# A change to a kernel

A Trainium2 kernel in raw Bass. Each change is traced through the code before it is run; then its result is given, and at the end why.

## The inputs

From the reference program:

~~~python
D_MODEL = 1024
BATCH = 1
SEQ = 512
DEPTH = 1
MEM_LEN = 256
HEAD_DIM = 64
ATTN_WIDTH = D_MODEL // 2
N_Q_HEADS = ATTN_WIDTH // HEAD_DIM
N_KV_HEADS = N_Q_HEADS // 4
Q_PER_KV = N_Q_HEADS // N_KV_HEADS
WINDOW = 128
BLOCK = 128
CONV_CH = D_MODEL // 4
CONV_WIDTH = 31
MEM_WIDTH = D_MODEL // 4
N_MEM_HEADS = MEM_WIDTH // HEAD_DIM
MIX_WIDTH = ATTN_WIDTH + CONV_CH + MEM_WIDTH
ROPE_THETA = 500000.0
ROPE_DIM = HEAD_DIM // 4
D_FF = 256 * math.ceil(8 * D_MODEL / 3 / 256)
EPS = 1e-6
Q_COLS = N_Q_HEADS * HEAD_DIM
KV_COLS = N_KV_HEADS * HEAD_DIM
GLU_COLS = 2 * CONV_CH
MQ_COLS = N_MEM_HEADS * HEAD_DIM
IN_COLS = Q_COLS + 2 * KV_COLS + GLU_COLS + MQ_COLS
SPLITS = [Q_COLS, Q_COLS + KV_COLS, Q_COLS + 2 * KV_COLS, Q_COLS + 2 * KV_COLS + GLU_COLS]
DEPTH_2 = 2
N_MIXERS = 2
N_HEADS = 16
N_KV_HEADS_2 = 4
GROUP = N_HEADS // N_KV_HEADS_2
IDX_HEADS = 8
IDX_DIM = 64
TOPK_MAX = 256
Q_BLOCK = 128
ROPE_THETA_2 = 10000.0
CONV_WIDTH_2 = 3
NORM_EPS = 1e-6
def setup_inputs(seed=0):
    out = dict(first_inputs(seed))
    for name, value in second_inputs(seed + 1).items():
        if name != "x":
            out[name + "_2"] = value
    return out
def setup_inputs(seed=0):
    import zlib
    import numpy as np
    out = dict(_drawn_inputs(seed))
    spreads = {}
    factors = {'g_q': 7.972,
     'g_k': 7.877,
     'sinks': 64.0,
     'b_dw': 3.859,
     'g_conv_ln': 2.918,
     'b_conv_ln': 8.0,
     'g_mem': 8.0,
     'g_mq': 8.0,
     'g_mk': 8.0,
     'norm1_g_2': 4.602,
     'norm2_g_2': 7.299,
     'attn_q_norm_g_2': 8.0,
     'attn_k_norm_g_2': 8.0,
     'idx_k_ln_g_2': 8.0,
     'idx_k_ln_b_2': 8.0}
    for name, (base, spread) in spreads.items():
        noise = np.random.default_rng([zlib.crc32(name.encode()), seed]).standard_normal(out[name].shape)
        drawn = base * np.exp(spread * noise) if base else spread * noise
        out[name] = __import__('jax').numpy.asarray(drawn.astype(out[name].dtype))
    for name, factor in factors.items():
        out[name] = (out[name] * factor).astype(out[name].dtype)
    return out
~~~

## The kernel

This version passes the check below. Parts that the changes do not touch are left out, as marked.

~~~python
from contextlib import ExitStack
import math
import numpy as np
import concourse.bass as bass
from concourse import mybir
ALU = mybir.AluOpType
ACT = mybir.ActivationFunctionType
F32 = mybir.dt.float32
F32R = mybir.dt.float32r
BF16 = mybir.dt.bfloat16
I32 = mybir.dt.int32
AX_X = mybir.AxisListType.X
P = 128
T = 512
D = 1024
KC = D // P
FF = 2816
FC = FF // P
M = 256
TT = T // P
MT = M // P
HD = 64
HV = HD + 1
RING = 4
LEAD = 3
WT = KC * P
DOWN_CUTS = (0, 6, 12, 17, 22)
UP_JOBS = 2 * FC
DOWN_JOBS = 4 * KC
ADA = 512
ADA_STEPS = 2 * 6 * D // ADA
ADA_PER_FFN = 8
# ... lines 33 to 62 left out
        self.sem, self.keys, self.given = sem, list(keys), 0
# ... lines 64 to 69 left out
def build(nc, A, out):
    ctx = ExitStack()
    with ctx:
        def sem(name):
            return ctx.enter_context(nc.semaphore(name))
        def keep(name, cols, dt=F32):
            return ctx.enter_context(nc.sbuf_tensor(name, [P, cols], dt))
        x = keep("x", KC * T)
        h_hi = keep("h_hi", KC * T, F32R)
        h_lo = keep("h_lo", KC * T, F32R)
        w_raw = keep("w_raw", RING * WT)
        w_hi = keep("w_hi", RING * WT, F32R)
        w_lo = keep("w_lo", RING * WT, F32R)
        tmp = keep("tmp", 4 * T)
        ssum = keep("ssum", T)
        ada_raw = keep("ada_raw", 2 * 2 * ADA)
        ada_sum = keep("ada_sum", ADA)
        ps = ctx.enter_context(nc.psum_tensor("ps", [P, 8 * T], F32))
        def stage_memory(wanted):
            with ExitStack() as s:
                return [s.enter_context(nc.sbuf_tensor(n, [P, c], dt)) for n, c, dt in wanted]
        hid_hi, hid_lo = stage_memory([("hid_hi", FC * T, F32R), ("hid_lo", FC * T, F32R)])
# ... lines 92 to 99 left out
        _, outA_lo, outA_hi = stage_memory([("under_outA", 4 * P, F32), ("outA_lo", KC * T, F32R), ("outA_hi", KC * T, F32R)])
        (matsB, _, qB, kB, vB, qi, ki, _, dmask, score, relu, pB, pTB, qnB, hsB, hrB, ropB, kraw,
         ident16B, mask16B, qscB, qnsB, osbB) = \
            stage_memory([
# ... lines 104 to 106 left out
                ("pTB", 4 * T, F32), ("qnB", 2 * T, F32), ("hsB", 2 * T, F32), ("hrB", T, F32), ("ropB", 2 * T, F32),
                ("kraw", T, F32), ("ident16B", P, BF16), ("mask16B", 2 * P, BF16), ("qscB", 64, F32), ("qnsB", 64, F32),
# ... lines 109 to 114 stand in the diff
        keep("stage_room", 2 * FC * T)
        ones = keep("ones", P)
        cols = keep("cols", NCOLS)
        modc = keep("modc", 2 * 6 * KC)
# ... lines 119 to 126 left out
        small = keep("small", 4 * 12)
        top8 = keep("top8", 8)
        shifted = keep("shifted", 8)
        qstd = keep("qstd", 8 * 8)
# ... lines 131 to 136 stand in the diff
        tab_one, tab_two, tab_sin, tab_cos = (ada_raw[:, n * T:(n + 1) * T] for n in range(4))
        def bank(n):
            return ps[:, n * T:(n + 1) * T]
        def chunk(t, k, width=T):
            return t[:, k * width:(k + 1) * width]
# ... lines 142 to 144 left out
        def f32(ap):
            return ap.bitcast(F32)
# ... lines 147 to 151 left out
        TILES_A = ["g0", "a0", "kA", "g1", "a1", "vA", "qA0", "qA1", "qA2", "qA3", "mq0", "mq1",
                   "mk0", "mk1", "mv0", "mv1"]
        TILES_B = ["ki", "wi", "qi0", "qi1", "qi2", "qi3", "vB0", "vB1", "kB0", "kB1"] + [f"qB{t}" for t in range(8)]
        first_job, at = {}, 0
# ... lines 156 to 167 left out
        w_in = [sem(f"w_in{s}") for s in range(RING)]
        w_hi_done = sem("w_hi_done")
        w_lo_done = sem("w_lo_done")
        job_done = sem("job_done")
        silu_done = sem("silu_done")
        hid_done = sem("hid_done")
        hid_hi_done = sem("hid_hi_done")
        hid_lo_done = sem("hid_lo_done")
# ... lines 176 to 206 left out
        y_lo_done = sem("y_lo_done")
        out_done = sem("out_done")
# ... lines 209 to 214 stand in the diff
        SPREAD_AT = {n: (0, 2) if n else (1, 0) for n in RAW}
        SHIFTED = range(3, 7)
        def ada_from(n):
            return 2 if n == 0 else 1
# ... lines 219 to 304 left out
        PAIRS = PAIRS_A + PAIRS_B
# ... lines 306 to 408 left out
        def after(eng, marks, key):
            eng.wait_ge(marks.sem, marks.value[key])
# ... lines 411 to 416 stand in the diff
            def load(first, i, step, src):
                slot, width = first % RING, src.shape[-1]
                sp.wait_ge(w_lo_done, i * step + (first + 1))
                sp.dma_start(w_raw[:, slot * WT:slot * WT + width], src).then_inc(w_in[slot], 16)
# ... lines 421 to 424 left out
            def ffn(n):
                J = first_job[f"ffn{n}"]
                if n:
                    for s in range(4):
                        up_tile(n, 0, s)
# ... lines 430 to 436 stand in the diff
                             .rearrange("a p n -> (a p) n"))
            def project(stage, count):
                J = first_job[stage]
                with sp.Fori(0, count // 4) as i:
                    for s in range(4):
                        load(J + s, i, 4, tile_of(WEIGHTS[stage], i * 4 + s))
            sp.dma_start(cols[:, :], A["cols"]).then_inc(consts_in, 16)
# ... lines 444 to 451 left out
            def swap_halves(t):
# ... lines 453 to 464 left out
                half = 8 if t in TILES_A else HD // 2
# ... lines 466 to 494 left out
        def _(pool):
# ... lines 496 to 518 left out
            def split(first):
                slot = first % RING
                pool.wait_ge(w_hi_done, first + 1)
                pool.wait_ge(w_lo_done, first + RING)
                for half in range(2):
                    at = slot * WT + half * WT // 2
                    low = pool.tensor_tensor(w_lo[:, at:at + WT // 2], w_raw[:, at:at + WT // 2],
                                             f32(w_hi[:, at:at + WT // 2]), ALU.subtract)
                low.then_inc(w_lo_done, 1)
# ... lines 528 to 608 left out
        def _(pe):
# ... lines 610 to 622 left out
            def moving(k, lo=0, width=T):
                return h_hi[:, k * T + lo:k * T + lo + width], h_lo[:, k * T + lo:k * T + lo + width]
# ... lines 625 to 640 left out
            def first_two(js, n, pairs=1):
# ... lines 642 to 649 left out
                for pair in range(pairs):
                    last = pair == pairs - 1
# ... lines 652 to 666 left out
            def ffn(n):
                J = first_job[f"ffn{n}"]
                N = 2 * n
                def up(i, first=False, normed_first=None):
                    if first:
                        first_two(J, N, RAW_PAIRS.get(N, 1))
                    if normed_first == 0:
                        pe.wait_ge(hid_done, i * 2 + (n * FC + 1))
                        take(J + 1, i)
                        for k in range(KC):
                            pe.wait_ge(h_lo_done, N * KC + k + 1)
                            for s in range(2):
                                mm = product(None, bank(s), [(weights(J + s, k), moving(k))], k == 0, k == KC - 1)
                                if k == KC - 1:
                                    mm.then_inc(job_done, 1)
                    for s in range(2 * RAW_PAIRS.get(N, 1) if first else 2 if normed_first == 0 else 0, 4):
                        if s % 2 == 0:
                            pe.wait_ge(hid_done, i * 2 + (n * FC + s // 2 + 1))
                        take(J + s, i)
# ... lines 686 to 695 stand in the diff
                        take(js, i, 8)
                        c0, c1 = DOWN_CUTS[part], DOWN_CUTS[part + 1]
                        product(None, bank(4 + tile),
                                [(weights(js, c - c0), (chunk(hid_hi, c), chunk(hid_lo, c))) for c in range(c0, c1)],
                                part == 0, part == 3).then_inc(job_done, 1)
# ... lines 701 to 709 stand in the diff
                with pe.Fori(0, KC // 4) as i:
                    for s in range(4):
# ... lines 712 to 747 left out
            def tile_job(tiles, stage, m, n_norm, between):
# ... lines 749 to 752 left out
                dest = tile_bank(t)
# ... lines 754 to 1066 left out
        def _(act):
            def split(first, i, step):
                slot = first % RING
                act.wait_ge(w_in[slot], i * (16 * step // RING) + 16 * (first // RING + 1))
                act.wait_ge(job_done, i * step + (first + 1))
                act.activation(chunk(w_hi, slot, WT), chunk(w_raw, slot, WT), ACT.Copy).then_inc(w_hi_done, 1)
            def lead(first, i=0, step=4):
                if first + LEAD < JOBS or step > 4:
                    split(first + LEAD, i, step)
# ... lines 1076 to 1083 left out
            def norm(n, shift):
# ... lines 1085 to 1093 left out
                if n == 0:
                    for early in range(RING, RING + 2):
                        split(RAW[n] + early, 0, 4)
                for k in range(KC):
                    act.wait_ge(normed, KC * n + k + 1)
                    if k < KC - 1:
# ... lines 1100 to 1106 stand in the diff
                        act.activation(ada_sum[:, :], ada_sum[:, :], ACT.Silu).then_inc(silu_done, 1)
            def tables(which, sign):
                after(act, g_misc, (which, "clamp"))
                act.activation(tab_sin, tab_one, ACT.Sin, scale=sign).then_inc(a_misc.at((which, "sin")), 1)
                act.activation(tab_two, tab_one, ACT.Abs).then_inc(a_misc.at((which, "abs")), 1)
                after(act, a_misc, (which, "abs"))
                act.activation(tab_cos, tab_two, ACT.Sin, bias=tiny[:, 1:2], scale=-1.0)\
                    .then_inc(a_misc.at((which, "cos")), 1)
# ... lines 1115 to 1121 stand in the diff
                                lead(J + 3, i)
                        elif not (first and s == 0):
# ... lines 1124 to 1129 stand in the diff
                            act.wait_ge(gate_scaled, n + 2 if n else u + 1)
                            if n < 2:
                                act.activation(chunk(tmp, u), chunk(tmp, u), ACT.Silu).then_inc(silu_done, 1)
                            else:
                                act.activation(chunk(tmp, u), chunk(tmp, u), ACT.Silu, bias=shift_out(2 * n, 0))\
                                    .then_inc(silu_done, 1)
                        elif s % 2 == 0:
                            act.wait_ge(job_done, i * 4 + (J + s + 1 + RING))
                            act.wait_ge(hid_done, i * 2 + (F + 1))
                            act.activation(chunk(tmp, u), bank(s), ACT.Silu).then_inc(silu_done, 1)
                        else:
# ... lines 1141 to 1156 stand in the diff
                    tables(("tabA", "tabB")[n], col(("sign_a", "sign_b")[n]))
                if n < 3:
# ... lines 1159 to 1165 stand in the diff
                J = first_job[stage]
                with act.Fori(0, KC // 4) as i:
# ... lines 1168 to 1205 left out
            def query_std(which, count):
                mine = [QUERIES[which == "B"].index(t) for t in TURNED_SQUARES if t[1] == which]
                first, last = 2 * TT * mine[0], 2 * TT * (mine[-1] + 1)
# ... lines 1209 to 1213 left out
                act.activation(qstd[:, last:count], bank(4 if which == "B" else 7)[:, last:count], ACT.Sqrt, bias=tiny[:, 0:1],
                               scale=1.0 / HD).then_inc(a_misc.at("std" + which), 1)
# ... lines 1216 to 1414 left out
        def _(dve):
            def split(first, i=0, step=4):
                slot = first % RING
                dve.wait_ge(w_hi_done, i * step + (first + 1))
                dve.tensor_tensor(chunk(w_lo, slot, WT), chunk(w_raw, slot, WT), f32(chunk(w_hi, slot, WT)),
                                  ALU.subtract).then_inc(w_lo_done, 1)
            def lead(first, i=0, step=4):
                if first + LEAD < JOBS or step > 4:
                    split(first + LEAD, i, step)
# ... lines 1424 to 1431 left out
            def update_x(r, j, b, gates, job, i, step):
                dve.wait_ge(job_done, i * step + (job + 1 + RING))
                here = x[:, bass.ds(j * T, T)]
                dve.scalar_tensor_tensor(here, bank(b), gates[:, bass.ds(j, 1)], here, ALU.mult, ALU.add)\
                    .then_inc(x_done, 1)
# ... lines 1437 to 1441 left out
            def shift_through(n, q):
                job, acc = RAW[n] + q, shift_sum(n, q)
# ... lines 1444 to 1453 left out
            def norm(n, gain, shift):
# ... lines 1455 to 1464 left out
                rstd, ring = bank(6), 3
                if n == 0:
                    ring = 2
                    dve.tensor_copy(ssum[:, :], rstd).then_inc(rstd_kept, 1)
                    dve.wait_ge(rstd_kept, 1)
                    dve.wait_ge(job_done, 2 + RING)
                    dve.tensor_tensor(ada_sum[:, :], bank(0), ssum[:, :], ALU.mult).then_inc(gate_scaled, 1)
                    dve.tensor_tensor(chunk(tmp, 2), bank(1), ssum[:, :], ALU.mult).then_inc(up_scaled, 1)
                for k in range(KC + 1):
# ... lines 1474 to 1480 stand in the diff
                        dve.wait_ge(silu_done, 1)
# ... lines 1482 to 1488 stand in the diff
                    dve.tensor_copy(ssum[:, :], rstd).then_inc(rstd_kept, 1)
                    dve.wait_ge(rstd_kept, n + 1)
                if n in SHIFTED:
                    after(dve, p_misc, f"shift{n}")
                    for s in range(2):
                        width = shift_sum(n, s).shape[-1]
# ... lines 1495 to 1500 stand in the diff
                                         col(g, 0, KC), ALU.add, ALU.mult).then_inc(d_misc.at(f"geff{n}"), 1)
            def ffn(n, gain, shift, gates, next_gain=None):
                norm(2 * n, gain, shift)
# ... lines 1504 to 1526 left out
                def ada_total(a):
                    dve.wait_ge(ada_back_in, a * 64 + 64)
                    dve.tensor_reduce(ada_four[:, :], ada_back.rearrange("p (b q) -> p q b", q=4), AX_X, ALU.add)\
                        .then_inc(ada_four_done, 1)
# ... lines 1531 to 1544 stand in the diff
                            if totals and s == 3:
                                ada_total(i + (n * ADA_PER_FFN - ada_from(n) - 1))
# ... lines 1547 to 1568 left out
                        elif s % 2:
                            dve.wait_ge(job_done, i * 4 + (J + s + 1 + RING))
                            dve.wait_ge(silu_done, i * 2 + (n * FC + u + 1))
                            dve.wait_ge(hid_lo_done, i * 2 + (n * FC + u + 1))
                            dve.tensor_tensor(chunk(tmp, 2 + u), chunk(tmp, u), bank(s), ALU.mult)\
                                .then_inc(hid_done, 1)
# ... lines 1575 to 1587 stand in the diff
                                sum_x(2 * n + 1, i * 2 + t, t)
                            if next_gain is not None:
# ... lines 1590 to 1596 stand in the diff
                    up(ada_from(n), True)
# ... lines 1598 to 1605 stand in the diff
                    gains(2 * n - 2, f"n1_{n - 1}", 6 * n - 5, 12 * n)
                    gains(2 * n - 1, f"n2_{n - 1}", 6 * n - 2, 12 * n)
# ... lines 1608 to 1614 stand in the diff
                J = first_job[stage]
                clear_sum(r)
                for i in range(KC // 4):
                    for s in range(4):
                        if stage == "outC" or i * 4 + s + LEAD >= KC:
                            if i * 4 + s + LEAD == KC:
                                dve.wait_ge(w_lo_done, J + KC + RING)
# ... lines 1622 to 1667 left out
            def pair_max(pair, qns):
                n, q = keys_of(pair), query_column(pair)
                top_, shift = small2(0, pair), small2(1, pair)
# ... lines 1671 to 1693 left out
            def keep_turned(pair, pT, width):
                X = PAIRS.index(pair)
# ... lines 1696 to 2014 left out
    for n, (gate, up, down, l) in enumerate(ffns):
# ... lines 2016 to 2053 left out
~~~

## The check

Each version is built for the chip and then run in the instruction-level simulator with its race detector on. The run must end, and the outputs must be finite and agree with the reference within bounds. A version can fail by a data race, a semaphore race, a deadlock, NaN or inf, wrong values, a read of memory that it has not written, or a refusal by the build. The simulator fills memory that was never written with NaN and refuses most reads of bytes that still belong to an earlier tile.

## Change 1, to the kernel above

~~~diff
--- before.py
+++ after.py
@@ -109,6 +109,9 @@
                 ("osbB", 4 * P, F32)])
         _, ada_turned = stage_memory([("under_turned", 42 * T, F32), ("ada_turned", ADA, F32)])
         _, raw2_hi, raw2_lo = stage_memory([("under_raw2", 28 * T, F32), ("raw2_hi", KC * T, F32R), ("raw2_lo", KC * T, F32R)])
+        _, t_hi, t_lo = stage_memory([("under_t", 6 * T, F32), ("t_hi", 8 * T, F32R), ("t_lo", 8 * T, F32R)])
+        _, hid_whole = stage_memory([("under_hid", FC * T, F32), ("hid_whole", FC * T, F32)])
+        _, t_sum, h_whole = stage_memory([("under_sums", (FC + 10) * T, F32), ("t_sum", 4 * T, F32), ("h_whole", KC * T, F32)])
         zc, _, c_sb, tap, y_hi, y_lo = stage_memory([
             ("zc", 2 * (PAD_B + T), F32), ("roomC", 508, F32), ("c_sb", 2 * T, F32), ("tap", 2 * T, F32), ("y_hi", KC * T, F32R),
             ("y_lo", KC * T, F32R)])
@@ -131,6 +134,7 @@
         qinv = keep("qinv", 8 * 8)
         wi = keep("wi", TT * 8)
         spare = keep("spare", 1)
+        shift_gap = keep("shift_gap", KC // 2)
         ada_four = keep("ada_four", ADA // P)
         ada_room = nc.dram_tensor("ada_room", (P, 4 * TT), F32).ap()
         ada_part, ada_back = wi[:, 0:4 * TT], wi[:, 4 * TT:8 * TT]
@@ -209,6 +213,19 @@
         swaps_cleared = sem("swaps_cleared")
         pos_in = sem("pos_in")
         prep = sem("prep")
+        t_sum_done = sem("t_sum_done")
+        t_hi_done = sem("t_hi_done")
+        t_lo_done = sem("t_lo_done")
+        shift_gap_done = sem("shift_gap_done")
+        w_sum_done = sem("w_sum_done")
+        first_hi_done = sem("first_hi_done")
+        first_lo_done = sem("first_lo_done")
+        third_hi_done = sem("third_hi_done")
+        third_lo_done = sem("third_lo_done")
+        part_done = sem("part_done")
+        part_kept = sem("part_kept")
+        up_sum_done = sem("up_sum_done")
+        gate_sum_done = sem("gate_sum_done")
         RAW = {n: first_job[stage] for n, stage in enumerate(("ffn0", "mixA", "ffn1", "mixB", "ffn2", "mixC", "ffn3"))}
         RAW_PAIRS = {n: 2 if n == 0 else 1 for n in RAW}
         TOTAL_AT = {n: (0, 1) if n else (0, KC - 2) for n in RAW}
@@ -411,6 +428,54 @@
         def after_nth(eng, marks, n):
             if n >= 0:
                 eng.wait_ge(marks.sem, n + 1)
+        HT = T // 2
+        HW = WT // 2
+        UNIT0 = 4
+        UNITS = FC - UNIT0
+        SEVEN = (3,)
+        PART = {"A11": 1, "A12": 2, "S2": 3, "S1": 4, "S3": 5}
+        KEPT = {"A11": 1, "S2": 2, "S1": 3, "S3": 4}
+        W_SUM = {"S3": 1, "S1": 2, "S2": 3, "S4": 4}
+        def unit_job(n, u):
+            return first_job[f"ffn{n}"] + 2 * u
+        def nth_unit(n, u):
+            return UNITS * SEVEN.index(n) + u - UNIT0
+        def half_of(n, name):
+            slot = {"A11": 0, "A12": 0, "S3": 1, "S2": 2, "S4": 2, "S1": 3, "A22": 3}[name]
+            at = ((first_job[f"ffn{n}"] + slot) % RING) * WT
+            return at + (HW if name in ("A12", "S4", "A22") else 0)
+        def raw_half(n, u, which):
+            slot = (unit_job(n, u) + which // 2) % RING
+            return w_raw[:, slot * WT + (which % 2) * HW:slot * WT + (which % 2 + 1) * HW]
+        def raw_arrived(eng, n, u, i, which):
+            job = unit_job(n, u) + which
+            eng.wait_ge(w_in[job % RING], i * 16 + 16 * (job // RING + 1))
+        def unit_bank(u, what):
+            at = {"a": (0, 2), "b": (1, 3), "c": (4, 5), "e": (6, 7)}[what][u % 2]
+            return ps[:, at * T:at * T + HT]
+        def two_banks(first, second):
+            return ps.rearrange("p (h t) -> p h t", t=T)[:, first:second + 1:second - first, 0:HT]
+        def gate_banks(u):
+            return two_banks(*((1, 4), (3, 5))[u % 2])
+        def up_banks(u):
+            return two_banks(*((0, 6), (2, 7))[u % 2])
+        def gate_sum(u):
+            return chunk(tmp, u % 2)
+        def kept_part(u, name):
+            if name in ("A11", "S2"):
+                at = (u % 2) * T + (HT if name == "S2" else 0)
+            else:
+                at = 2 * T + (HT if name == "S1" else 0)
+            return tmp[:, at:at + HT]
+        def sum_room(n):
+            return ada_raw[:, 0:HW]
+        def t_place(t, k):
+            return t[:, k * WT:(k + 1) * WT]
+        def t_room(k, f=None):
+            at = (k % 2) * WT
+            return t_sum[:, at:at + WT] if f is None else t_sum[:, at + f * HT:at + (f + 1) * HT]
+        def fresh(n, k, ring):
+            return chunk(h_whole, k) if n % 2 == 0 and n // 2 in SEVEN else chunk(tmp, k % ring)
         block = ctx.enter_context(nc.Block())
         @block.sync
         def _(sp):
@@ -430,7 +495,10 @@
                 with sp.Fori(1, FC // 2) as i:
                     for s in range(4):
                         up_tile(n, i, s)
-                with sp.Fori(0, KC) as j:
+                if n in SEVEN:
+                    for s in range(8):
+                        load(J + UP_JOBS + s, 0, 4, A[f"down{n}"][s % 2, :, DOWN_CUTS[s // 2] * P:DOWN_CUTS[s // 2 + 1] * P])
+                with sp.Fori(2 if n in SEVEN else 0, KC) as j:
                     for s in range(4):
                         load(J + UP_JOBS + s, j, 4,
                              A[f"down{n}"][bass.ds(j, 1), :, DOWN_CUTS[s] * P:DOWN_CUTS[s + 1] * P]
@@ -686,10 +754,46 @@
                         ready = (lambda k: pe.wait_ge(h_lo_done, N * KC + k + 1)) if s == normed_first else None
                         product(ready, bank(s), [(weights(J + s, k), moving(k)) for k in range(KC)], True, True)\
                             .then_inc(job_done, 1)
-                def down(i):
+                def half_product(dest, name, moving_of, first, last):
+                    at = half_of(n, name)
+                    for c in range(KC // 2):
+                        cut = slice(at + c * P, at + (c + 1) * P)
+                        m_hi, m_lo = moving_of(c)
+                        pe.matmul(dest, w_hi[:, cut], m_hi, start=first and c == 0, stop=False, skip_group_check=not first)
+                        pe.matmul(dest, w_hi[:, cut], m_lo, start=False, stop=False, skip_group_check=not first)
+                        mm = pe.matmul(dest, w_lo[:, cut], m_hi, start=False, stop=c == KC // 2 - 1, skip_group_check=not first)
+                    return mm
+                def t_moving(f):
+                    return lambda k: (t_hi[:, k * WT + f * HT:k * WT + (f + 1) * HT],
+                                      t_lo[:, k * WT + f * HT:k * WT + (f + 1) * HT])
+                def h_moving(row, half):
+                    return lambda k: moving(row * (KC // 2) + k, half * HT, HT)
+                def unit(i, e):
+                    u = UNIT0 + e
+                    m, F, g = nth_unit(n, u), n * FC + u, unit_job(n, u)
+                    a, b, c = (unit_bank(u, what) for what in "abc")
+                    pe.wait_ge(hid_done, i * 2 + (F + 1))
+                    pe.wait_ge(first_lo_done, i * 2 + (m + 1))
+                    half_product(a, "A11", h_moving(0, 0), True, False).then_inc(part_done, 1)
+                    half_product(b, "A12", h_moving(1, 0), True, True).then_inc(part_done, 1)
+                    pe.wait_ge(w_lo_done, i * 4 + (g + 1 + RING))
+                    pe.wait_ge(part_kept, i * 8 + (4 * m + KEPT["A11"]))
+                    half_product(a, "S2", t_moving(1), False, False).then_inc(part_done, 1)
+                    pe.wait_ge(w_lo_done, i * 4 + (g + 2 + RING))
+                    half_product(c, "S1", t_moving(0), True, False).then_inc(part_done, 1)
+                    pe.wait_ge(third_lo_done, i * 2 + (m + 1))
+                    pe.wait_ge(part_kept, i * 8 + (4 * m + KEPT["S2"]))
+                    half_product(a, "S3", t_moving(2), False, False).then_inc(part_done, 1)
+                    pe.wait_ge(part_kept, i * 8 + (4 * m + KEPT["S1"]))
+                    half_product(c, "S4", h_moving(1, 1), False, True).then_inc(job_done, 1)
+                    pe.wait_ge(part_kept, i * 8 + (4 * m + KEPT["S3"]))
+                    half_product(a, "A22", t_moving(3), False, True).then_inc(job_done, 1)
+                def down(i, by_parts=False):
                     for s in range(8):
-                        tile, part = s // 4, s % 4
+                        tile, part = (s % 2, s // 2) if by_parts else (s // 4, s % 4)
                         js = J + UP_JOBS + s
+                        if by_parts and part == 0:
+                            pe.wait_ge(hid_done, n * FC + FC - 2 + tile + 3)
                         pe.wait_ge(hid_lo_done, n * FC + DOWN_CUTS[part + 1] + 2)
                         if part == 0:
                             pe.wait_ge(x_done, i * 2 + (8 * (2 * n + 1) + tile - 1))
@@ -701,9 +805,17 @@
                 up(0, True, 2)
                 if n == 0:
                     up(1, False, 0)
-                with pe.Fori(2 if n == 0 else 1, FC // 2) as i:
-                    up(i)
-                with pe.Fori(0, KC // 2) as i:
+                if n in SEVEN:
+                    up(1)
+                    pe.wait_ge(t_lo_done, KC // 2 * (SEVEN.index(n) + 1))
+                    with pe.Fori(0, UNITS // 2) as i:
+                        for e in range(2):
+                            unit(i, e)
+                    down(0, True)
+                else:
+                    with pe.Fori(2 if n == 0 else 1, FC // 2) as i:
+                        up(i)
+                with pe.Fori(1 if n in SEVEN else 0, KC // 2) as i:
                     down(i)
             def project(stage, r, ready_sem, ready, hi, lo):
                 J = first_job[stage]
@@ -1100,7 +1212,7 @@
                         act.wait_ge(raw_read, (KC - 1) * n + k + 1)
                     else:
                         act.wait_ge(job_done, RAW[n] + 2 * RAW_PAIRS[n] + RING)
-                    act.activation(chunk(h_hi, k), chunk(tmp, k % (2 if n == 0 else 3)), ACT.Identity, bias=shift[:, k:k + 1])\
+                    act.activation(chunk(h_hi, k), fresh(n, k, 2 if n == 0 else 3), ACT.Identity, bias=shift[:, k:k + 1])\
                         .then_inc(h_hi_done, 1)
                     if n == 0 and k == 1:
                         act.wait_ge(gate_scaled, 1)
@@ -1115,7 +1227,7 @@
             def ffn(n, shift, next_gain=None):
                 norm(2 * n, shift)
                 J = first_job[f"ffn{n}"]
-                def up(i, first=False):
+                def up(i, first=False, others=False):
                     for s in range(4):
                         if first and n == 0:
                             if s == 0:
@@ -1124,6 +1236,8 @@
                             lead(J + s, i)
                         u = s // 2
                         F = n * FC + u
+                        if others and s >= 2:
+                            t_high(s - 2)
                         if first and s == 0 and n == 0:
                             pass
                         elif first and s % 2 == 0 and u < RAW_PAIRS.get(2 * n, 0):
@@ -1141,16 +1255,117 @@
                             act.wait_ge(hid_done, i * 2 + (F + 3))
                             act.activation(hid_hi[:, bass.ds(i * (2 * T) + u * T, T)], chunk(tmp, 2 + u), ACT.Copy)\
                                 .then_inc(hid_hi_done, 1)
-                def down(i, last):
+                def hidden_high(u, i=0):
+                    act.wait_ge(hid_done, i * 2 + (n * FC + u + 3))
+                    act.activation(hid_hi[:, bass.ds(i * (2 * T) + u * T, T)],
+                                   (hid_whole if u >= UNIT0 else tmp)[:, (u if u >= UNIT0 else 2 + u % 2) * T:
+                                                                      (u + 1 if u >= UNIT0 else 3 + u % 2) * T], ACT.Copy)\
+                        .then_inc(hid_hi_done, 1)
+                def gate_silu(u):
+                    act.wait_ge(job_done, unit_job(n, u) + 1 + RING)
+                    act.wait_ge(hid_done, n * FC + u + 1)
+                    act.activation(chunk(tmp, u % 2), bank(2 * (u % 2)), ACT.Silu).then_inc(silu_done, 1)
+                def t_high(k):
+                    act.wait_ge(t_sum_done, 4 * (KC // 2 * SEVEN.index(n) + k + 1))
+                    act.activation(t_place(t_hi, k), t_room(k), ACT.Copy, scale=-1.0).then_inc(t_hi_done, 1)
+                def first_high_of(u, i, e):
+                    raw_arrived(act, n, u, i * 2, 0)
+                    if u == UNIT0 and e is None:
+                        act.wait_ge(job_done, unit_job(n, u) + 1)
+                    else:
+                        act.wait_ge(part_done, i * 10 + (5 * nth_unit(n, u - 1) + PART["A12"]))
+                    at = half_of(n, "A11")
+                    act.activation(w_hi[:, at:at + WT], w_raw[:, (unit_job(n, u) % RING) * WT:(unit_job(n, u) % RING + 1) * WT],
+                                   ACT.Copy).then_inc(first_hi_done, 1)
+                def third_high_of(u, i, e):
+                    act.wait_ge(w_sum_done, i * 8 + (4 * nth_unit(n, u) + W_SUM["S3"]))
+                    if u == UNIT0 and e is None:
+                        act.wait_ge(job_done, unit_job(n, u) + 2)
+                    else:
+                        act.wait_ge(part_done, i * 10 + (5 * nth_unit(n, u - 1) + PART["S3"]))
+                    at = half_of(n, "S3")
+                    act.activation(w_hi[:, at:at + HW], sum_room(n), ACT.Copy).then_inc(third_hi_done, 1)
+                def second_high_of(u, i, which):
+                    act.wait_ge(w_sum_done, i * 8 + (4 * nth_unit(n, u) + W_SUM[("S4", "S1")[which]]))
+                    act.wait_ge(job_done, i * 4 + (unit_job(n, u - 1) + 1 + which + RING))
+                    at, slot = half_of(n, ("S2", "S1")[which]), (unit_job(n, u) + which) % RING
+                    act.activation(w_hi[:, at:at + WT], w_raw[:, slot * WT:(slot + 1) * WT], ACT.Copy).then_inc(w_hi_done, 1)
+                def keep_part(i, u, name):
+                    m = nth_unit(n, u)
+                    act.wait_ge(part_done, i * 10 + (5 * m + PART[name]))
+                    if name == "A11":
+                        act.wait_ge(hid_done, i * 2 + (n * FC + u + 1))
+                    if name == "S1":
+                        act.wait_ge(hid_done, i * 2 + (n * FC + u + 2))
+                    act.activation(kept_part(u, name), unit_bank(u, "c" if name == "S1" else "a"), ACT.Copy)\
+                        .then_inc(part_kept, 1)
+                def unit(i, e, last=False):
+                    u = UNIT0 + e
+                    v = u + 1
+                    keep_part(i, u, "A11")
+                    if last:
+                        hidden_high(UNIT0)
+                        early_down(0)
+                    else:
+                        first_high_of(v, i, e)
+                    keep_part(i, u, "S2")
+                    keep_part(i, u, "S1")
+                    keep_part(i, u, "S3")
+                    if last:
+                        early_down(1)
+                        early_down(2)
+                    else:
+                        third_high_of(v, i, e)
+                        second_high_of(v, i, 0)
+                    act.wait_ge(gate_sum_done, i * 2 + (nth_unit(n, u) + 1))
+                    act.activation(gate_sum(u), gate_sum(u), ACT.Silu).then_inc(silu_done, 1)
+                    if not last:
+                        second_high_of(v, i, 1)
+                def early_down(s):
+                    job, m = J + UP_JOBS + s, nth_unit(n, FC - 1)
+                    slot = job % RING
+                    act.wait_ge(w_in[slot], 16 * (job // RING + 1))
+                    if s < 2:
+                        act.wait_ge(part_done, 5 * m + PART[("A12", "S3")[s]])
+                    else:
+                        act.wait_ge(job_done, job + 1)
+                    act.activation(chunk(w_hi, slot, WT), chunk(w_raw, slot, WT), ACT.Copy).then_inc(w_hi_done, 1)
+                def units():
+                    up(0, True, others=True)
+                    lead(J + 4)
+                    t_high(2)
+                    gate_silu(2)
+                    t_high(3)
+                    first_high_of(UNIT0, 0, None)
+                    hidden_high(2)
+                    third_high_of(UNIT0, 0, None)
+                    gate_silu(3)
+                    second_high_of(UNIT0, 0, 0)
+                    hidden_high(3)
+                    second_high_of(UNIT0, 0, 1)
+                    with act.Fori(0, UNITS // 2 - 1) as i:
+                        for e in range(2):
+                            unit(i, e)
+                    unit(UNITS // 2 - 1, 0)
+                    unit(UNITS // 2 - 1, 1, last=True)
+                def down(i, last, by_parts=False):
                     for s in range(8):
                         if not (last and s >= 8 - LEAD):
                             split(J + UP_JOBS + s + LEAD, i, 8)
+                        if by_parts and s < 4:
+                            for u in range(UNIT0 + 1 if s == 0 else UNIT0 + 2 + 4 * s, UNIT0 + 6 + 4 * s):
+                                if (s, u) == (0, UNIT0 + 1):
+                                    act.wait_ge(job_done, J + UP_JOBS + RING)
+                                hidden_high(u)
                         if s % 4 == 3 and n < 3:
                             square_x(2 * n + 1, i * 2 + s // 4, s // 4)
                             raw_high(i * 2 + s // 4, next_gain)
-                up(0, True)
-                with act.Fori(1, FC // 2) as i:
-                    up(i)
+                if n in SEVEN:
+                    units()
+                else:
+                    up(0, True)
+                    with act.Fori(1, FC // 2) as i:
+                        up(i)
                 if n in (1, 2):
                     after(act, d_misc, f"geff{2 * n - 1}")
                 if n < 2:
@@ -1159,7 +1374,8 @@
                     with act.Fori(0, KC // 2) as i:
                         down(i, False)
                 else:
-                    with act.Fori(0, KC // 2 - 1) as i:
+                    down(0, False, by_parts=True)
+                    with act.Fori(1, KC // 2 - 1) as i:
                         down(i, False)
                     down(KC // 2 - 1, True)
             def project(stage, r, next_gain):
@@ -1474,7 +1690,7 @@
                     if k < KC:
                         if k >= ring:
                             dve.wait_ge(h_lo_done, KC * n + k - ring + 1)
-                        dve.scalar_tensor_tensor(chunk(tmp, k % ring), chunk(x, k), gain[:, k:k + 1], rstd,
+                        dve.scalar_tensor_tensor(fresh(n, k, ring), chunk(x, k), gain[:, k:k + 1], rstd,
                                                  ALU.mult, ALU.mult).then_inc(normed, 1)
                     if n == 0 and k == 3:
                         dve.wait_ge(up_scaled, 1)
@@ -1482,7 +1698,7 @@
                         dve.tensor_tensor(chunk(tmp, 2), ada_sum[:, :], chunk(tmp, 2), ALU.mult).then_inc(hid_done, 1)
                     if k:
                         dve.wait_ge(h_hi_done, KC * n + k)
-                        dve.scalar_tensor_tensor(chunk(h_lo, k - 1), chunk(tmp, (k - 1) % ring), shift[:, k - 1:k],
+                        dve.scalar_tensor_tensor(chunk(h_lo, k - 1), fresh(n, k - 1, ring), shift[:, k - 1:k],
                                                  f32(chunk(h_hi, k - 1)), ALU.add, ALU.subtract)\
                             .then_inc(h_lo_done, 1)
                 if n:
@@ -1495,6 +1711,10 @@
                         copied = dve.tensor_copy(shift_out(n, s)[0:width, :],
                                                  bank(7)[0:width, 8 + 2 * (n - 3) + s:9 + 2 * (n - 3) + s])
                     copied.then_inc(d_misc.at(f"shift{n}"), 1)
+                if n % 2 == 0 and n // 2 in SEVEN:
+                    dve.tensor_tensor(shift_gap[:, :], shift[:, 0:KC // 2], shift[:, KC // 2:KC], ALU.subtract)\
+                        .then_inc(shift_gap_done, 1)
+                    dve.wait_ge(shift_gap_done, SEVEN.index(n // 2) + 1)
             def gains(n, g, scale_at, need):
                 dve.wait_ge(ada_done, need + 1)
                 dve.scalar_tensor_tensor(geff[:, n * KC:(n + 1) * KC], modc[:, scale_at * KC:(scale_at + 1) * KC], 1.0,
@@ -1531,14 +1751,20 @@
                     dve.wait_ge(ada_four_done, a + 1)
                     dve.tensor_tensor(modc[:, bass.ds(a * 4, 4)], ada_four[:, :],
                                       cols[:, bass.ds(a * 4 + COLS["ada_b"][0], 4)], ALU.add).then_inc(ada_done, 1)
-                def up(i, modulation, first=False, totals=False):
+                def up(i, modulation, first=False, totals=False, others=False):
                     for s in range(4):
+                        if others and s == 2:
+                            t_sums(0)
                         if first and n == 0:
                             if s == 0:
                                 lead(J + 3, i)
                         elif not (first and s == 0):
                             lead(J + s, i)
                         u = s // 2
+                        if others and s >= 2:
+                            t_low(s - 2)
+                            if s == 2:
+                                t_sums(1)
                         if modulation:
                             for k in range(2 * s, 2 * s + 2):
                                 modulate(i + (n * ADA_PER_FFN - ada_from(n)), k)
@@ -1575,13 +1801,130 @@
                             hidden_low(i, u)
                     if modulation:
                         ada_partial(i + (n * ADA_PER_FFN - ada_from(n)))
-                def down(i, last):
+                def t_sums(k):
+                    first, near, far = 4 * (KC // 2 * SEVEN.index(n) + k), chunk(h_whole, k), chunk(h_whole, k + KC // 2)
+                    low, up_shift = slice(0, HT), shift[:, k + KC // 2:k + KC // 2 + 1]
+                    high = slice(HT, T)
+                    dve.tensor_tensor(t_room(k, 0), near[:, high], near[:, low], ALU.subtract).then_inc(t_sum_done, 1)
+                    dve.scalar_tensor_tensor(t_room(k, 2), near[:, high], shift_gap[:, k:k + 1], far[:, high],
+                                             ALU.add, ALU.subtract).then_inc(t_sum_done, 1)
+                    dve.wait_ge(t_sum_done, first + 1)
+                    dve.scalar_tensor_tensor(t_room(k, 1), far[:, high], up_shift, t_room(k, 0),
+                                             ALU.add, ALU.subtract).then_inc(t_sum_done, 1)
+                    dve.wait_ge(t_sum_done, first + 3)
+                    dve.scalar_tensor_tensor(t_room(k, 3), far[:, low], up_shift, t_room(k, 1),
+                                             ALU.add, ALU.subtract).then_inc(t_sum_done, 1)
+                def t_low(k):
+                    dve.wait_ge(t_hi_done, KC // 2 * SEVEN.index(n) + k + 1)
+                    dve.scalar_tensor_tensor(t_place(t_lo, k), t_room(k), -1.0, f32(t_place(t_hi, k)),
+                                             ALU.mult, ALU.subtract).then_inc(t_lo_done, 1)
+                def third_sum(u, i):
+                    raw_arrived(dve, n, u, i * 2, 0)
+                    raw_arrived(dve, n, u, i * 2, 1)
+                    dve.tensor_tensor(sum_room(n), raw_half(n, u, 0), raw_half(n, u, 2), ALU.add).then_inc(w_sum_done, 1)
+                def first_sum(u, i):
+                    dve.wait_ge(w_sum_done, i * 8 + (4 * nth_unit(n, u) + W_SUM["S3"]))
+                    dve.tensor_tensor(raw_half(n, u, 2), raw_half(n, u, 2), raw_half(n, u, 3), ALU.add).then_inc(w_sum_done, 1)
+                def second_sum(u, i):
+                    dve.wait_ge(first_lo_done, i * 2 + (nth_unit(n, u) + 1))
+                    dve.wait_ge(w_sum_done, i * 8 + (4 * nth_unit(n, u) + W_SUM["S1"]))
+                    dve.tensor_tensor(raw_half(n, u, 0), raw_half(n, u, 0), raw_half(n, u, 2), ALU.add).then_inc(w_sum_done, 1)
+                def fourth_sum(u, i):
+                    dve.wait_ge(w_sum_done, i * 8 + (4 * nth_unit(n, u) + W_SUM["S2"]))
+                    dve.tensor_tensor(raw_half(n, u, 1), raw_half(n, u, 1), raw_half(n, u, 0), ALU.add).then_inc(w_sum_done, 1)
+                def first_low_of(u, i):
+                    at, slot = half_of(n, "A11"), unit_job(n, u) % RING
+                    dve.wait_ge(first_hi_done, i * 2 + (nth_unit(n, u) + 1))
+                    dve.tensor_tensor(w_lo[:, at:at + WT], chunk(w_raw, slot, WT), f32(w_hi[:, at:at + WT]),
+                                      ALU.subtract).then_inc(first_lo_done, 1)
+                def third_low_of(u, i):
+                    at = half_of(n, "S3")
+                    dve.wait_ge(third_hi_done, i * 2 + (nth_unit(n, u) + 1))
+                    dve.tensor_tensor(w_lo[:, at:at + HW], sum_room(n), f32(w_hi[:, at:at + HW]),
+                                      ALU.subtract).then_inc(third_lo_done, 1)
+                def second_low_of(u, i, which):
+                    at, slot = half_of(n, ("S2", "S1")[which]), (unit_job(n, u) + which) % RING
+                    dve.wait_ge(w_hi_done, i * 4 + (unit_job(n, u) + which + 1))
+                    dve.tensor_tensor(w_lo[:, at:at + WT], chunk(w_raw, slot, WT), f32(w_hi[:, at:at + WT]),
+                                      ALU.subtract).then_inc(w_lo_done, 1)
+                def up_and_gate(u):
+                    dve.wait_ge(job_done, unit_job(n, u) + 2 + RING)
+                    dve.wait_ge(silu_done, n * FC + u + 1)
+                    dve.wait_ge(hid_lo_done, n * FC + u + 1)
+                    dve.tensor_tensor(chunk(tmp, 2 + u % 2), chunk(tmp, u % 2), bank(2 * (u % 2) + 1), ALU.mult)\
+                        .then_inc(hid_done, 1)
+                def whole_low(u):
+                    dve.wait_ge(hid_hi_done, n * FC + u + 1)
+                    here = chunk(hid_whole if u >= UNIT0 else tmp, u if u >= UNIT0 else 2 + u % 2)
+                    dve.tensor_tensor(chunk(hid_lo, u), here, f32(chunk(hid_hi, u)), ALU.subtract).then_inc(hid_lo_done, 1)
+                def unit(i, e, last=False):
+                    u = UNIT0 + e
+                    v, m = u + 1, nth_unit(n, u)
+                    if last:
+                        whole_low(UNIT0)
+                        split(J + UP_JOBS)
+                    else:
+                        third_sum(v, i)
+                        first_sum(v, i)
+                        first_low_of(v, i)
+                        second_sum(v, i)
+                        fourth_sum(v, i)
+                    dve.wait_ge(part_kept, i * 8 + (4 * m + KEPT["S3"]))
+                    dve.tensor_tensor(unit_bank(u, "e"), kept_part(u, "S3"), kept_part(u, "S1"), ALU.add).then_inc(up_sum_done, 1)
+                    if last:
+                        split(J + UP_JOBS + 1)
+                    else:
+                        third_low_of(v, i)
+                    dve.wait_ge(job_done, i * 4 + (unit_job(n, u) + 1 + RING))
+                    both = gate_sum(u).rearrange("p (h t) -> p h t", h=2)
+                    dve.tensor_tensor(both, both, gate_banks(u), ALU.add).then_inc(gate_sum_done, 1)
+                    if last:
+                        split(J + UP_JOBS + 2)
+                    else:
+                        second_low_of(v, i, 0)
+                    dve.wait_ge(job_done, i * 4 + (unit_job(n, u) + 2 + RING))
+                    dve.wait_ge(silu_done, i * 2 + (n * FC + u + 1))
+                    dve.wait_ge(up_sum_done, i * 2 + (m + 1))
+                    dve.scalar_tensor_tensor(hid_whole[:, bass.ds(i * (2 * T) + u * T, T)].rearrange("p (h t) -> p h t", h=2),
+                                             up_banks(u), -1.0, both, ALU.mult, ALU.mult).then_inc(hid_done, 1)
+                    if not last:
+                        second_low_of(v, i, 1)
+                def units():
+                    up(0, False, True, others=True)
+                    t_sums(2)
+                    lead(J + 4)
+                    t_low(2)
+                    t_sums(3)
+                    up_and_gate(2)
+                    whole_low(2)
+                    t_low(3)
+                    third_sum(UNIT0, 0)
+                    first_sum(UNIT0, 0)
+                    first_low_of(UNIT0, 0)
+                    second_sum(UNIT0, 0)
+                    fourth_sum(UNIT0, 0)
+                    third_low_of(UNIT0, 0)
+                    second_low_of(UNIT0, 0, 0)
+                    up_and_gate(3)
+                    whole_low(3)
+                    second_low_of(UNIT0, 0, 1)
+                    with dve.Fori(0, UNITS // 2 - 1) as i:
+                        for e in range(2):
+                            unit(i, e)
+                    unit(UNITS // 2 - 1, 0)
+                    unit(UNITS // 2 - 1, 1, last=True)
+                def down(i, last, by_parts=False):
                     for s in range(8):
                         if last and n in (1, 2) and 8 - LEAD <= s < 10 - LEAD:
                             shift_through(2 * n + 1, s - (8 - LEAD))
                         if not (last and (n != 2 and s >= 8 - LEAD or s == 7)):
                             split(J + UP_JOBS + s + LEAD, i, 8)
-                        if s % 4 == 3:
+                        if by_parts and s < 4:
+                            for u in range(UNIT0 + 1 if s == 0 else UNIT0 + 2 + 4 * s, UNIT0 + 6 + 4 * s):
+                                whole_low(u)
+                        if by_parts and s >= 6:
+                            update_x(2 * n + 1, s - 6, s - 2, gates, J + UP_JOBS + s, 0, 8)
+                        if s % 4 == 3 and not by_parts:
                             t = s // 4
                             update_x(2 * n + 1, i * 2 + t, 4 + t, gates, J + UP_JOBS + s, i, 8)
                             if n < 3:
@@ -1590,7 +1933,10 @@
                                 raw_low(2 * n + 1, i * 2 + t, next_gain)
                         if last and n == 2 and s == 7:
                             split(J + UP_JOBS + s + LEAD, i, 8)
-                up(0, False, True)
+                if n in SEVEN:
+                    units()
+                else:
+                    up(0, False, True)
                 if n == 0:
                     up(1, False)
                 if n < 3:
@@ -1598,8 +1944,8 @@
                     with dve.Fori(ada_from(n) + 1, ada_from(n) + ADA_PER_FFN) as i:
                         up(i, True, totals=True)
                     dve.wait_ge(ada_part_done, (n + 1) * ADA_PER_FFN)
-                with dve.Fori(ada_from(n) + ADA_PER_FFN if n < 3 else 1, FC // 2) as i:
-                    up(i, False)
+                    with dve.Fori(ada_from(n) + ADA_PER_FFN, FC // 2) as i:
+                        up(i, False)
                 if n < 3:
                     ada_total((n + 1) * ADA_PER_FFN - 1)
                 if n in (1, 2):
@@ -1608,7 +1954,9 @@
                     after(dve, d_misc, f"geff{2 * n - 1}")
                 if n < 3:
                     clear_sum(2 * n + 1)
-                with dve.Fori(0, KC // 2 - 1) as i:
+                if n in SEVEN:
+                    down(0, False, by_parts=True)
+                with dve.Fori(1 if n in SEVEN else 0, KC // 2 - 1) as i:
                     down(i, False)
                 down(KC // 2 - 1, True)
             def project(stage, r, gates, next_gain):
~~~

### Trace

1. Hunks in order.
- Memory: adds overlays `t_hi`/`t_lo` (6T to 22T), `hid_whole` (22T to 44T), `t_sum` (32T to 36T) and `h_whole` (36T to 44T), plus `shift_gap` and 13 semaphores.
- Helpers: `unit_job`, `half_of`, `raw_arrived`, `unit_bank`, `kept_part`, `sum_room`, `fresh`, with `SEVEN = (3,)`, `UNIT0 = 4`, `UNITS = 18`.
- SP: the first two down trips of ffn 3 load by parts.
- PE: `half_product`, `unit`, `down(by_parts)`; units 4 to 21 use the seven-product scheme.
- ACT: norm reads `fresh`; `t_high`, `first_high_of`, `third_high_of`, `second_high_of`, `keep_part`, `units`.
- DVE: norm writes `fresh`; `shift_gap`, `t_sums`, `t_low`, the four weight sums, three low splits, `unit`, `units`.

2. Ring counting convention. The `load` of job f waits `w_lo_done >= f + 1` on its first trip. DVE `split` increments `w_lo_done` once per job, and ACT `split` waits `job_done >= first + 1` before overwriting a slot. PE waits `w_lo_done` at `g + 1 + RING`. So job j finished means `w_lo_done = j + 5`, and the load of f needs job f-4 split. `w_in[slot]` rises by 16 per load into that slot, so job j has arrived at `16 * (j // 4 + 1)`.

3. Overlays: does `t_hi` meet live bytes? `hid_hi` is 0 to 22T and `hid_lo` 22T to 44T. `t_hi`/`t_lo` cover `hid_hi` chunks 6 to 21. During the units only `hid_hi` chunks 0 to 4 are written. `hidden_high(5)` onward sits behind `act.wait_ge(job_done, J + UP_JOBS + RING)`, the last unit's last job. `hid_whole` chunk u is the same bytes as `hid_lo` chunk u, and `whole_low` rewrites it elementwise in place after reading it. `t_sum` is `hid_whole` chunks 10 to 13, and `h_whole` is chunks 14 to 21; the t-parts are consumed long before unit 10. These close.

4. `h_whole` (36T to 44T) has the same offset as `raw2_lo`. Is `raw2` still read by PE in `first_two` when norm 6 writes `fresh`? The lines choosing raw storage for stage 6 are left out, so this stays open and unweighted.

5. `t_sums`: part 1 needs part 0 and waits `first + 1`; part 3 needs part 1, the third increment, and waits `first + 3`. `t_high` waits all four. `t_sums(2)` reuses the room of k = 0 after `t_low(0)`, which had waited for `t_hi_done`, so ACT's read is over. `shift_gap` is waited on before use. Operands are SBUF fp32 and legal.

6. PSUM banks for unit 4: a = 0, b = 1, c = 4, e = 6. Unit 2 used banks 0 and 1. PE waits `hid_done >= n*FC + 5`, and `up_and_gate(2)` is the increment that reaches n*FC + 5 under the base of 2 that `hidden_high` shows. This orders the reuse. ACT reads bank a only after `part_done`, and PE resumes on it after `part_kept`. Each DVE sum has at most one PSUM input. That is ordered.

7. Prologue weight reuse for unit 4: `first_high_of` waits `job_done >= J + 9`, job J+4, the last user of ring slot J+0. `third_high_of` waits `J + 10`, job J+5. `second_high_of` waits `J + 6 + 5` and `J + 7 + 5`, jobs J+6 and J+7. All match `half_of`'s slots.

8. The arrival wait inside the loop. `third_sum(u, i)` says `raw_arrived(dve, n, u, i * 2, 0)`, and `first_high_of` says `raw_arrived(act, n, u, i * 2, 0)`. The helper waits `i * 16 + 16 * (job // RING + 1)` on what it is given. One trip of `dve.Fori(0, UNITS // 2 - 1)` covers two units, four jobs, one load per slot, so the count should rise by 16 per trip. That is also what ACT `split` uses: `i * (16 * step // RING)` with step 4. The other counters agree with one increment of i per two units: `i * 8 + 4 * m` on `w_sum_done`, `i * 4` on `job_done`. The value passed, `i * 2`, makes the arrival wait rise by 32 per trip.

9. Trip 0 by hand. For e = 0, v = 5, job J+10: threshold `16 * ((J+10)//4 + 1)`, correct. For e = 1, v = 6, job J+12: correct. With i = 0 the factor is hidden. At the end of trip 0 DVE has run `second_low_of` for unit 6, jobs J+12 and J+13, so `w_lo_done = J + 18`.

10. Trip 1, e = 0. The unit prepared is 7, whose first job is J+14. The code has v = 5, job J+10, passed value 2: threshold `32 + 16 * ((J+10)//4 + 1)`, which equals `16 * ((J+18)//4 + 1)`. That is the arrival of job J+18, unit 9, in the same slot, rather than J+14.

11. Can J+18 arrive? SP `load` for J+18 waits `w_lo_done >= J + 19`. The value is J+18, and the next increment is `second_low_of` of unit 7 with which = 0. On DVE this stands after `third_sum(v, i)`, the very instruction that is blocked. ACT is blocked likewise in `first_high_of(v, i, e)`. Both raw sums of unit 7 and its first split therefore wait on a load that waits for unit 7's own split. No other printed line increments `w_lo_done` here, and `w_in` is raised only by loads. This suspicion does not close: DVE, ACT and SP form a cycle, with PE waiting behind them on unit 7's `first_lo_done`.

12. Could the loop variable carry a different stride? `dve.Fori(0, UNITS // 2 - 1)` has 8 trips, followed by the literal `unit(UNITS // 2 - 1, 0)`, so i is a trip number stepping by 1. The output address `i * (2 * T) + u * T` confirms this. J's alignment drops out, since adding 32 always means two ring turns.

13. Remaining places, briefly. `down(0, True)` on PE takes tile s % 2 and part s // 2, and SP loads `s % 2` with the cut `s // 2`; ACT's `early_down` and DVE's three `split` calls cover jobs 0 to 2, matching LEAD. The `KEPT` and `PART` orders match PE's issue order. None of this is reached.

14. Weighing. The stall at trip 1 of the unit loop is independent of schedule, because the needed load is behind the waiter itself. The `raw2_lo` overlap could show a race earlier, but its lines are hidden. The forecast is a hang: DVE and ACT wait on `w_in` for a load that SP cannot issue.

Verdict before the run: it deadlocks (chance of passing: 3 in 100).

### Result

The version deadlocked.

~~~text
DeadlockException: Deadlock detected!
simulate(): machine quiescent with 29 timeline(s) still parked — deadlock:
  core 0 I-13099: parked on SemWait { wait: SyncWait { sync_type: semaphore, id: 110, ant_name: Some("w_in0"), wait_mode: sem_ge_reg, wait_value: None, wait_reg: Some("DVE_tmp_13096") }, receive_overhead_ns: 11 }
  core 0 I-13407: parked on SemWait { wait: SyncWait { sync_type: semaphore, id: 96, ant_name: Some("barrier_Pool_Activation_PE_DVE_SP_gather"), wait_mode: sem_ge_imm, wait_value: Some(4), wait_reg: None }, receive_overhead_ns: 8 }
  core 0 I-13445: parked on SemWait { wait: SyncWait { sync_type: semaphore, id: 115, ant_name: Some("w_lo_done"), wait_mode: sem_ge_reg, wait_value: None, wait_reg: Some("SP_tmp_664") }, receive_overhead_ns: 0 }
  core 0 I-6739: parked on SemWait { wait: SyncWait { sync_type: semaphore, id: 168, ant_name: Some("part_kept"), wait_mode: sem_ge_reg, wait_value: None, wait_reg: Some("PE_tmp_6736") }, receive_overhead_ns: 29 }
[cut]
~~~

## Trying a fix

Steps 8 to 11 found it: DVE, parked on `w_in0`, is in `third_sum`; SP's parked `load` waits on `w_lo_done`. PE's `part_kept` wait corrects step 11: ACT stops before `keep_part(i, u, "S2")`. All three `raw_arrived` calls need plain `i`. The message is cut.

~~~diff
--- before.py
+++ after.py
@@ -1270,5 +1270,5 @@
                     act.activation(t_place(t_hi, k), t_room(k), ACT.Copy, scale=-1.0).then_inc(t_hi_done, 1)
                 def first_high_of(u, i, e):
-                    raw_arrived(act, n, u, i * 2, 0)
+                    raw_arrived(act, n, u, i, 0)
                     if u == UNIT0 and e is None:
                         act.wait_ge(job_done, unit_job(n, u) + 1)
@@ -1820,6 +1820,6 @@
                                              ALU.mult, ALU.subtract).then_inc(t_lo_done, 1)
                 def third_sum(u, i):
-                    raw_arrived(dve, n, u, i * 2, 0)
-                    raw_arrived(dve, n, u, i * 2, 1)
+                    raw_arrived(dve, n, u, i, 0)
+                    raw_arrived(dve, n, u, i, 1)
                     dve.tensor_tensor(sum_room(n), raw_half(n, u, 0), raw_half(n, u, 2), ALU.add).then_inc(w_sum_done, 1)
                 def first_sum(u, i):
~~~

Each trip covers four jobs, so each slot's threshold now rises by 16 with its one load; trip 1 asks for J+10+4 = J+14, which SP can already load. The literal trip 8 reaches J+42, the last unit's first job. No space or count changes. The remaining risk is a fault the hang hid: the later units or the by-parts down. The printed waits of these two recount consistently. Chance of passing: 88 in 100.

The patched version passed the check.

The pass confirms that the hang is gone and that it hid no second fault the check finds; the patched version was not run on a chip. The patch cures the fault and gives up no overlap and no part of the change. The printed code has no further `raw_arrived` call to mend. The three calls were changed in one run, so none is proven alone.

## Why change 1 failed

The rule, from `load` and the loop bounds: an arrival wait may rise per trip only by what the loads of that trip add to its semaphore. One `Fori` trip covers two units, four jobs, so one load and 16 per ring slot.

Before the change ACT's `split` kept to this with `i * (16 * step // RING)`, which is `i * 16` at step 4. On a chip the waits of the failing version could not be met either, so the kernel would hang there too; not run.

The trace in hindsight. Steps 8 to 11 decided it, and their arithmetic on the arrival wait and on `w_lo_done` holds.

Two steps are false in part. Step 11 puts PE at unit 7's `first_lo_done`. PE is still in unit 6, where S3 needs `part_kept` at 8 + 2 = 10 and only 9 is reached. Step 13 ends with "None of this is reached", which holds for the down code but not for the `KEPT` and `PART` orders: trip 0 already uses them for units 4 and 5.

Step 4 was left open on unprinted lines. The patched version keeps those overlays and passes, so the checker finds no fault there.

To carry over. When a wait in a loop takes its count from the trip number, recompute its rise per trip from what the increments to its semaphore really add, including any factor already inside a helper. Run the second trip by hand, since trip 0 hides a wrong stride.
